# A change to a kernel

A Trainium2 kernel in raw Bass. Each change is traced through the code before it is run; then its result is given, and at the end why.

## The inputs

From the reference program:

~~~python
D_MODEL = 1024
BATCH = 1
SEQ = 256
DEPTH = 2
GRID_W = 64
CTX_LEN = 256
CONV_CH = 256
CONV_WIDTH = 31
NAT_HEADS = 4
NAT_HEAD_DIM = 64
NAT_W = NAT_HEADS * NAT_HEAD_DIM
NAT_KH = 8
NAT_KW = 16
FNET_GROUPS = 4
FNET_GROUP_DIM = 64
FNET_W = FNET_GROUPS * FNET_GROUP_DIM
GQA_Q_HEADS = 8
GQA_KV_HEADS = 2
GQA_HEAD_DIM = 64
GQA_Q_W = GQA_Q_HEADS * GQA_HEAD_DIM
GQA_KV_W = GQA_KV_HEADS * GQA_HEAD_DIM
GQA_WINDOW = 128
GQA_BLOCK = 128
ROPE_BASE = 10000.0
PEER_HEADS = 8
PEER_N_KEYS = 128
PEER_N_EXPERTS = PEER_N_KEYS * PEER_N_KEYS
PEER_TOPK = 16
PEER_D_KEY = 256
PEER_CHUNK = 128
N_BRANCH = 4
LN_EPS = 1e-5
NEG_INF = -1e30
DEEPNORM_ALPHA = (2 * DEPTH) ** 0.25
DEEPNORM_BETA = (8 * DEPTH) ** -0.25
IN_SIZES = (2 * CONV_CH, NAT_W, NAT_W, NAT_W, FNET_W, GQA_Q_W, GQA_KV_W, GQA_KV_W, N_BRANCH * D_MODEL)
IN_TOTAL = sum(IN_SIZES)
kernel_name = "hybrid_parallel_branch_peer_diffusion_block"
_drawn_inputs = setup_inputs
def setup_inputs(seed: int = 0) -> dict:
    key = jax.random.key(seed)
    ks = jax.random.split(key, 28)
    f32 = jnp.float32
    D = D_MODEL
    L = DEPTH
    def nrm(k, shape, s):
        return jax.random.normal(k, shape, f32) * s
    return {
        "x": nrm(ks[0], (BATCH, SEQ, D), 1.0),
        "c": nrm(ks[1], (BATCH, D), 1.0),
        "ctx": nrm(ks[2], (BATCH, CTX_LEN, D), 1.0),
        "c_ctx": nrm(ks[3], (D,), 1.0),
        "w_ada": nrm(ks[4], (L, D, 6 * D), D ** -0.5),
        "b_ada": nrm(ks[5], (L, 6 * D), 0.01),
        "w_in": nrm(ks[6], (L, D, IN_TOTAL), D ** -0.5),
        "b_in": nrm(ks[7], (L, IN_TOTAL), 0.01),
        "conv_w": nrm(ks[8], (L, CONV_WIDTH, CONV_CH), CONV_WIDTH ** -0.5),
        "conv_b": nrm(ks[9], (L, CONV_CH), 0.01),
        "conv_ln_g": 1.0 + nrm(ks[10], (L, CONV_CH), 0.1),
        "conv_ln_b": nrm(ks[11], (L, CONV_CH), 0.01),
        "nat_rpb": nrm(ks[12], (L, NAT_HEADS, 2 * NAT_KH - 1, 2 * NAT_KW - 1), 0.1),
        "gqa_sink": nrm(ks[13], (L, GQA_Q_HEADS), 1.0),
        "w_branch_a": nrm(ks[14], (L, CONV_CH, D), CONV_CH ** -0.5),
        "w_branch_b": nrm(ks[15], (L, NAT_W, D), NAT_W ** -0.5),
        "w_branch_c": nrm(ks[16], (L, FNET_W, D), FNET_W ** -0.5),
        "w_branch_d": nrm(ks[17], (L, GQA_Q_W, D), GQA_Q_W ** -0.5),
        "w_out": nrm(ks[18], (L, D, D), D ** -0.5 * DEEPNORM_BETA),
        "ln1_g": 1.0 + nrm(ks[19], (L, D), 0.1),
        "ln1_b": nrm(ks[20], (L, D), 0.01),
        "peer_wq": nrm(ks[21], (L, D, PEER_HEADS * PEER_D_KEY), D ** -0.5),
        "peer_k1": nrm(ks[22], (L, PEER_HEADS, PEER_N_KEYS, PEER_D_KEY // 2), (PEER_D_KEY // 2) ** -0.5),
        "peer_k2": nrm(ks[23], (L, PEER_HEADS, PEER_N_KEYS, PEER_D_KEY // 2), (PEER_D_KEY // 2) ** -0.5),
        "peer_u": nrm(ks[24], (L, PEER_N_EXPERTS, D), D ** -0.5),
        "peer_v": nrm(ks[25], (L, PEER_N_EXPERTS, D), DEEPNORM_BETA),
        "ln2_g": 1.0 + nrm(ks[26], (L, D), 0.1),
        "ln2_b": nrm(ks[27], (L, D), 0.01),
    }
def setup_inputs(seed=0):
    import zlib
    import numpy as np
    out = dict(_drawn_inputs(seed))
    spreads = {}
    factors = {'b_in': 4.754,
     'conv_b': 16.24,
     'conv_ln_b': 22.208,
     'nat_rpb': 5.342,
     'gqa_sink': 8.0,
     'ln2_b': 2.857}
    for name, (base, spread) in spreads.items():
        noise = np.random.default_rng([zlib.crc32(name.encode()), seed]).standard_normal(out[name].shape)
        drawn = base * np.exp(spread * noise) if base else spread * noise
        out[name] = __import__('jax').numpy.asarray(drawn.astype(out[name].dtype))
    for name, factor in factors.items():
        out[name] = (out[name] * factor).astype(out[name].dtype)
    return out
~~~

## The kernel

This version passes the check below. Parts that the changes do not touch are left out, as marked.

~~~python
import concourse.bass as bass
from concourse import mybir
from contextlib import ExitStack
F32 = mybir.dt.float32
BF16 = mybir.dt.bfloat16
U32 = mybir.dt.uint32
ALU = mybir.AluOpType
ACT = mybir.ActivationFunctionType
AX = mybir.AxisListType.X
D = 1024
P = 128
TOK = 256
TT = TOK // P
KD = D // P
DEPTH = 2
GRID_W = 64
ROWS = TOK // GRID_W
TAPS = 31
DH = 64
# ... lines 20 to 24 left out
HEADS, TOPK, NKEY = 8, 16, 128
# ... lines 26 to 32 left out
C_NV, C_GQ, C_GK, C_GV, C_GATE = 8, 12, 16, 17, 18
R_ADA, R_CB, R_CG, R_CLB, R_GQ, R_CW, R_L1, R_L2, R_END = 50, 98, 100, 102, 104, 108, 170, 186, 202
GRP = 4
# ... lines 36 to 39 left out
NW = 3
LEAD = 6
TILE = 2 * D
GATE_A = TILE + 4 * P
GATE_B = TILE + 6 * P
SLOT = GATE_B
# ... lines 46 to 48 left out
ROW_SLOTS = 6
LAT0, CTX0, LAT1 = 0, 1, 2
class Front:
    def __init__(self, layer, stream, units, own, tiles=tuple(range(TT)), weights=None):
        self.l, self.s, self.units, self.own, self.tiles, self.weights = layer, stream, units, own, tiles, weights
        self.t0, self.nt = tiles[0], len(tiles)
        self.cols = slice(self.t0 * P, (self.t0 + self.nt) * P)
class Back:
    def __init__(self, layer, stream, f, front, early, apart):
        self.l, self.s, self.f, self.front, self.early, self.apart = layer, stream, f, front, early, apart
# ... lines 59 to 74 left out
BL0 = Back(0, 0, LAT0, FL0, False, True)
# ... lines 76 to 126 left out
    def add(self, ins):
        self.n += 1
        ins.then_inc(self.sem, 1)
        return ins
    def wait(self):
        self.eng.wait_ge(self.sem, self.n)
    def link(self, ins):
        self.add(ins)
        self.wait()
# ... lines 136 to 138 left out
NORM_COUNTS = dict(stat=1, std=1, xn=TT)
TURN_COUNTS = dict(xnT=TT, u_ready=TT)
LN_COUNTS = {**NORM_COUNTS, **TURN_COUNTS}
CONV_COUNTS = dict(conv_done=1, cmean=1, csq=1, cvar=1, cstd=1, cnorm=1, ya=1)
# ... lines 143 to 153 stand in the diff
    if r.own:
        n["unit"] += 6
# ... lines 156 to 159 left out
def build(nc, x, ctx, ccols, cols_c, w_ada, w_rows, w_in, w_gate, w_out, w_q, w_key, b_in, nat_bias, gqa_sink, peer_uv0, peer_uv1,
          ident_c, wave_c, band_c, iota_c, strip_c, out):
    es = ExitStack()
    with es:
# ... lines 164 to 167 left out
        def part(of, at, shape, dt=F32):
# ... lines 169 to 181 left out
        uT = sb("uT", [P, KD, TOK])
        scratch = sb("scratch", [P, TT, D])
        W = sb("W", [P, NW, SLOT])
        X = sb("X", [P, 2, TT, D])
# ... lines 186 to 196 left out
        ident = sb("ident", [P, P])
# ... lines 198 to 202 left out
        cols = sb("cols", [P, DEPTH, R_END])
# ... lines 204 to 206 left out
        mod = sb("mod", [P, DEPTH, 2, 48])
        stage_c = sb("stage_c", [P, 2, 2 * P])
        gT = sb("gT", [P, 2, TOK])
        eT = sb("eT", [P, 2, TOK], U32)
# ... lines 211 to 218 left out
        mv = sb("mv", [P, TT, 2])
        sd = sb("sd", [P, TT])
# ... lines 221 to 239 left out
        mT = part(mix, 18 * TOK, [KD, TOK])
        oT = part(mix, 0, [KD, TOK])
        qT = part(mix, 0, [2, 4, TOK])
        segs = part(mix, TILE, [2, TT, 4 * NKEY])
        xtmp = mix[:, TILE:TILE + D]
# ... lines 245 to 256 left out
        isel_a = part(mix, 2 * TILE - 2 * HEADS * TOPK, [2, HEADS * TOPK])
# ... lines 258 to 271 left out
        ts = part(small, 1024, [HEADS, TOPK])
# ... lines 273 to 279 left out
        PS = es.enter_context(nc.psum_tensor("PS", [P, 8 * 512], F32))
        kept_gates = nc.dram_tensor("kept_gates", [KD, P, KEPT * TOK], F32, kind="Internal").ap()
        xrows = nc.dram_tensor("xrows", [3, TT, 2, GRP, NR, 3, D // 2], BF16, kind="Internal").ap()
        def bank(i, a=0, b=512):
            return PS[:, i * 512 + a:i * 512 + b]
        def two(i):
            return PS[:, i * 512:(i + 2) * 512]
# ... lines 287 to 308 left out
        mod_s = sem("mod_ready")
# ... lines 310 to 320 left out
            def at(self, n, v):
                return v + self.base.get(n, 0)
        at_of = {}
# ... lines 324 to 357 left out
        def mod_count(l, part_):
            return (1, 2)[part_] if l == 0 else 3
        def row_banks(f, tt):
            return (4, 4, 4) if f == LAT1 and tt == 0 else (2, 4, 2)
        def y_of(f, tt):
            return ysb[:, :] if tt == 0 else scratch[:, 1, :] if f == CTX0 else y_second
        def s_of(s, n, e):
            return bank((6 if s == 0 and n % 2 else 2) + e)
        def exp_of(s, n):
            if s:
                return part(scr, n % 3 * 2 * TOK, [2, TOK])
# ... lines 369 to 374 stand in the diff
        def _(sp):
            read_by, rows_asked = [], [0]
            def wtile(reader, value, *srcs):
                n = len(read_by)
                if n >= NW:
                    sp.wait_ge(*read_by[n - NW])
                read_by.append((reader, value))
                at = 0
                for src in srcs:
                    width = src.shape[-1]
                    sp.dma_start(W[:, n % NW, at:at + width], src).then_inc(w_land[n % NW], 16)
                    at += width
                return n % NW
            def rtile():
                n = rows_asked[0]
                if n == len(ROW_TILES):
                    return
                rows_asked[0] += 1
                if n >= ROW_SLOTS:
                    sp.wait_ge(row_done, n - ROW_SLOTS + 1)
                sp.dma_start(ring[:, n % ROW_SLOTS, :], w_rows[n]).then_inc(row_land[n % ROW_SLOTS], 16)
# ... lines 396 to 439 left out
            def back(b):
# ... lines 441 to 445 left out
                for j in range(KD):
                    if b.early:
                        merge_slot[j] = wtile(a["merged"], a.at("merged", 2 * j + 2), kept_gates[j],
                                              w_gate[l, j, :, TILE + 2 * P:GATE_A],
                                              w_gate[l, j, :, GATE_A + TILE + 2 * P:GATE_A + GATE_B])
                    else:
                        wtile(a["gate"], a.at("gate", 4 * j + 2), w_gate[l, j, :, 0:GATE_A])
                        if b is BL0:
# ... lines 454 to 463 stand in the diff
                if b.apart:
                    wtile(a["sc_ps"], a.at("sc_ps", 8), w_key[l])
# ... lines 466 to 468 left out
                for t in range(8):
                    wtile(a["wo"], a.at("wo", KD + 2 * t + 2), w_q[l, t])
                    if t == 2:
                        sp.wait_ge(a["xnT"], a.at("xnT", TT))
                        sp.dma_start(scr, w_key[l]).then_inc(a["kT_land"], 16)
            def early(b):
                a, before = at_of["early", b], at_of["back", BC0]
                sp.wait_ge(before["sel_s"], before.at("sel_s", 2 * TT))
# ... lines 477 to 480 left out
            def residual(f, tt):
                if f == LAT1:
                    a = at_of["residual", f]
                    sp.wait_ge(a["x_new"], a.at("x_new", tt + 1))
# ... lines 485 to 493 left out
        def _(pool):
# ... lines 495 to 506 left out
            def convolve(r):
# ... lines 508 to 514 left out
                for t in range(TAPS):
                    tap = cols[:, r.l, R_CW + 2 * t:R_CW + 2 * t + 2].unsqueeze(2).to_broadcast(both)
                    part_ = (sg, prod)[t % 2]
# ... lines 518 to 603 left out
            def residual(f, tt):
# ... lines 605 to 608 left out
            def ask(n):
                q, n = n // TOK, n % TOK
                f = ORDER[q]
# ... lines 612 to 625 stand in the diff
                                        bass.IndirectOffsetOnAxis(eT[:, f % 2, t:t + 1], 0)).then_inc(expert_land[slot], 16)
            def ask_ahead():
# ... lines 628 to 636 left out
        def _(pe):
            T = nc.tensor
            tiles, landed = [0], [0] * NW
            def arrived(transfers=1):
                n = tiles[0]
                tiles[0] += 1
                landed[n % NW] += 16 * transfers
                pe.wait_ge(w_land[n % NW], landed[n % NW])
                return n % NW
# ... lines 646 to 678 left out
            def row(at, col):
                for k in range(KD):
                    last = T.matmul(bank(at + k // 4, (k % 4) * P, (k % 4 + 1) * P),
                                    col[:, k:k + 1].to_broadcast([P, P]), ident[:, :], start=True, stop=True)
                return last
            front_slots = {}
            def front(r):
# ... lines 686 to 692 left out
                slot = None
# ... lines 694 to 698 left out
                for n, (kind, tile, blk, dst) in enumerate(r.units):
                    if r.weights:
                        slot = front_slots[tile]
                    elif not n or r.units[n - 1][1] != tile:
                        slot = front_slots[tile] = arrived()
# ... lines 704 to 733 left out
                dft, dftg, rot, _ = waves(r)
# ... lines 735 to 769 left out
            def gates(a):
                for j in range(KD):
                    at = 0
                    for g, kt in enumerate((2, 2, 2, 4)):
                        n = 4 * j + g
                        if g % 2 == 0:
                            slot = arrived()
# ... lines 777 to 791 left out
            def early(b):
# ... lines 793 to 795 left out
                for n in range(4 * KD):
                    g = n % 4
                    if g % 2 == 0:
                        slot = arrived()
# ... lines 800 to 817 left out
            def merge(a):
                for j in range(KD):
                    slot = arrived(3)
                    for m, (at, kt) in enumerate(((2, 2), (6, 4))):
# ... lines 822 to 824 left out
                        for k in range(kt):
                            w0 = KEPT * TOK + (2 * m + k) * P
                            last = T.matmul(bank(2 + n % 4, TOK, 2 * TOK), W[:, slot, w0:w0 + P], yb[:, at + k, :],
# ... lines 828 to 830 left out
            def turned(at, src):
                for k in range(KD):
                    last = T.transpose(bank(at + k // 4, (k % 4) * P, (k % 4 + 1) * P), src(k), ident[:, :])
# ... lines 834 to 855 stand in the diff
                                        start=(k == 0), stop=(k == KD - 1))
# ... lines 857 to 863 stand in the diff
                        pe.wait_ge(a["sc_s"], a.at("sc_s", n - 1))
                    for j in range(4):
# ... lines 866 to 868 left out
                for u in range(16):
                    unit(0, u)
                    if u and u % 4 == 0:
# ... lines 872 to 878 stand in the diff
                    if u == 0:
# ... lines 880 to 892 stand in the diff
                pe.wait_ge(a["sc_s"], a.at("sc_s", 8))
                for q in range(8):
                    if q == 7:
                        pe.wait_ge(a["sel"], a.at("sel", TT))
                        T.transpose(bank(5, 0, P), isel[:, 0, :], ident[:, :])
                        T.transpose(bank(5, P, 2 * P), ts[:, :, :].rearrange("p h k -> p (h k)"), ident[:, :])\
                            .then_inc(a["selT"], 1)
                        pe.wait_ge(a["sel_s"], a.at("sel_s", 2 * TT))
                    yield "sel"
                yield TILE_READY
                pe.wait_ge(a["xread"], a.at("xread", TT))
                yield "rows"
            def back(b):
                a, l, s = at_of["back", b], b.l, b.s
                nk = 4 if s == 0 else 2
                def scores(n):
# ... lines 909 to 912 left out
                    rows_ = [slice(e * DH, (e + 1) * DH) for e in range(2)]
# ... lines 914 to 959 left out
                if b.early:
                    pe.wait_ge(a["y"], a.at("y", len(JOBS)))
                    yield from merge(a)
                else:
                    yield from conv(a)
                    pe.wait_ge(a["y"], a.at("y", len(JOBS)))
# ... lines 966 to 971 stand in the diff
                        slot = arrived()
                    if n >= 4:
                        pe.wait_ge(a["wo_s"], a.at("wo_s", n - 3))
                    for k in range(KD):
                        last = T.matmul(bank(2 + n % 4, 0, TOK), W[:, slot, k * 2 * P + n % 2 * P:k * 2 * P + (n % 2 + 1) * P],
                                        mT[:, k, :], start=(k == 0), stop=(k == KD - 1))
                        if k == KD // 2 - 1:
                            yield "out"
# ... lines 980 to 988 stand in the diff
                                           oT[:, k, tt * P:(tt + 1) * P], ident[:, :])
                    last.then_inc(a["resT"], 1)
                    yield "sum"
                for q in range(2):
                    pe.wait_ge(a["rsum"], a.at("rsum", q + 1))
                    row(2 + 2 * q, cols[:, l, R_L1 + q * KD:R_L1 + (q + 1) * KD]).then_inc(a["rowp"], 1)
                yield "sum"
                yield "sum"
                pe.wait_ge(a["x_mid"], a.at("x_mid", TT))
                yield from transposes(a, a)
                for tt in range(TT):
                    pe.wait_ge(a["u_ready"], a.at("u_ready", tt + 1))
# ... lines 1001 to 1003 left out
                    last.then_inc(a["urow"], 1)
                    yield "rows"
                for u in range(21):
                    if u < 16:
                        if u % 2 == 0:
                            slot = arrived()
# ... lines 1010 to 1046 left out
            def residual(f, tt):
                a = at_of["residual", f]
                l, s = OF[f].l, OF[f].s
                r0, r1, r2 = row_banks(f, tt)
# ... lines 1051 to 1062 left out
            def experts():
                for q, f in enumerate(ORDER):
                    b = OF[f]
                    a = at_of["back", b]
                    def weigh(g):
# ... lines 1068 to 1071 left out
                        for h in range(2):
                            for k in range(GRP):
                                slot, _ = slot_of(q, g * GRP + k)
# ... lines 1075 to 1111 left out
        def _(act):
# ... lines 1113 to 1133 left out
            def spread(a, n, tiles, t0=0):
                act.wait_ge(a["stat"], a.at("stat", n + 1))
                A(sd[:, t0:t0 + tiles], mv[:, t0:t0 + tiles, 1:2].rearrange("p t a -> p (t a)"), ACT.Sqrt, bias=eps[:, 0:1])\
                    .then_inc(a["std"], 1)
# ... lines 1138 to 1147 left out
            def modulated(u_, l, s, tt, k, at, shift, scale):
                return A(u_[:, k, tt * P:(tt + 1) * P], bank(at + k // 4, (k % 4) * P, (k % 4 + 1) * P), ACT.Identity,
                         scale=mod[:, l, s, scale + k:scale + k + 1], bias=mod[:, l, s, shift + k:shift + k + 1])
# ... lines 1151 to 1212 left out
            def early(b):
                a, l = at_of["early", b], b.l
                yield from conv(a, l)
                for n in range(4 * KD):
# ... lines 1217 to 1227 left out
                    A(to, bank(2 + n % 4, 0, TOK), ACT.Tanh, scale=0.5,
                      bias=cols[:, l, C_GATE + g * KD + j:C_GATE + g * KD + j + 1]).then_inc(a["sig"], 1)
# ... lines 1230 to 1235 left out
            def merge():
                for n in range(2 * KD):
# ... lines 1238 to 1251 stand in the diff
                    if not tt and c >= 2:
                        act.wait_ge(a["top"], a.at("top", c - 1))
                    to = segs_b[:, 4 * c:4 * c + 4, :].rearrange("p g n -> p (g n)") if tt else segs_a[:, c % 2, :]
                    A(to, bank(4 + c % 2), ACT.Copy).then_inc(a["sc_s"], 1)
# ... lines 1256 to 1268 stand in the diff
                    if u == 6:
                        modulate_tile(1)
                    if u == 12:
                        rows_out(0)
                for u in range(16):
                    unit(1, u)
                    if u == 0:
# ... lines 1276 to 1283 stand in the diff
                for q in range(8):
                    if q == 7:
                        chosen(b, a, 1, 5)
                    yield "sel"
                yield TILE_READY
                rows_out(1)
                yield "rows"
            def stored(b, a, tt):
                to, last = xrows[b.f, tt], (GRP - 1) * NR
# ... lines 1293 to 1301 stand in the diff
            def back(b):
                a, l, s = at_of["back", b], b.l, b.s
# ... lines 1304 to 1314 left out
                def probs(n):
# ... lines 1316 to 1318 left out
                    if s == 0:
                        A(PT[:, 0:w], bank(4), ACT.Copy)
                        A(PT[:, w:2 * w], bank(0), ACT.Copy).then_inc(a["pts"], 1)
                    else:
                        A(PT[:, 0:2 * w], bank(4), ACT.Copy).then_inc(a["pts"], 1)
                def outputs(n):
                    br, c, qt = JOBS[n]
                    act.wait_ge(a["O"], a.at("O", n + 1))
                    A(yb[:, (2, 6)[br] + c, qt * P:(qt + 1) * P], bank(5, 0, P), ACT.Copy).then_inc(a["y"], 1)
# ... lines 1328 to 1336 left out
                if b.early:
                    yield from merge()
                else:
# ... lines 1340 to 1354 stand in the diff
                    yield "sum"
                yield from modulate(a, l, s, uT, 24, 32)
                for tt in range(TT):
                    yield "rows"
                for u in range(21):
                    yield "wq"
                    if u < 16:
                        act.wait_ge(a["wo"], a.at("wo", KD + u + 1))
                        A(qT[:, u // 4 % 2, u % 4, :], bank(2 + u % 2, 0, TOK), ACT.Copy).then_inc(a["wo_s"], 1)
# ... lines 1364 to 1367 left out
                    if u >= 4 and (u % 4 == 1 and u < 16 or u == 16):
# ... lines 1369 to 1371 left out
                        for tt in range(TT):
                            act.wait_ge(a["sc_ps"], a.at("sc_ps", 2 * c + tt + 1))
                            A(segs[:, c % 2, tt, :], bank(4 + tt), ACT.Copy).then_inc(a["sc_s"], 1)
# ... lines 1375 to 1380 left out
            def residual(f, tt):
# ... lines 1382 to 1422 left out
        def _(dve):
# ... lines 1424 to 1436 left out
            def spread(a, n, tiles, t0=0):
                dve.wait_ge(a["std"], a.at("std", n + 1))
                ch.link(V.reciprocal(sd[:, t0:t0 + tiles], sd[:, t0:t0 + tiles]))
            def normalised(dst, src, t):
                return V.tensor_scalar(dst, src, mv[:, t, 0:1], sd[:, t:t + 1], ALU.subtract, ALU.mult)
            def normed_rows(a, s, turn, tiles=tuple(range(TT))):
                stats([X[:, s, tt, :] for tt in tiles], a["stat"], tiles[0])
                spread(a, turn, len(tiles), tiles[0])
                for tt in tiles:
                    before = a.at("xnT", tt + 1 if a is at_of["norm", FL0] else tt + 1 - TT if len(tiles) == TT else 0)
# ... lines 1447 to 1459 left out
            def row_products():
                dve.wait_ge(crow_s, 2)
                for n, (l, i) in enumerate(ROW_TILES):
                    slot = n % ROW_SLOTS
# ... lines 1464 to 1635 left out
            def back(b):
# ... lines 1637 to 1641 left out
                def bounded(n):
# ... lines 1643 to 1664 left out
                    else:
                        V.tensor_scalar(st[:, q, 4:6], st[:, q, 2:4], -1.0, None, ALU.mult).then_inc(a["sm"], 1)
                def normed(n):
                    br, c, qt = JOBS[n]
                    q, d = n % 3, n % 2
                    dve.wait_ge(a["exp"], a.at("exp", n + 1))
                    if n >= 2:
                        dve.wait_ge(a["ptp"], a.at("ptp", n - 1))
                    if br:
                        ch.link(V.tensor_tensor(st[:, q, 6:8], st[:, q, 6:8], st[:, q, 8:10], ALU.add))
                    ch.link(V.reciprocal(st[:, q, 10:12], st[:, q, 6:8]))
                    for e in range(2):
                        last = V.tensor_scalar(stage_c[:, d, e * P:(e + 1) * P], ident[:, :], st[:, q, 10 + e:11 + e], None,
                                               ALU.mult)
                        if e:
                            last.then_inc(a["pn"], 1)
                        else:
                            ch.add(last)
                for n in range(len(JOBS) + 3):
                    if n < len(JOBS):
# ... lines 1685 to 1704 stand in the diff
                for tt in range(TT):
                    dve.wait_ge(a["resT"], a.at("resT", tt + 1))
                    V.scalar_tensor_tensor(scratch[:, tt, :], X[:, s, tt, :], ALPHA, two(2 + 2 * tt), ALU.mult, ALU.add)\
                        .then_inc(a["rsum"], 1)
# ... lines 1709 to 1721 stand in the diff
                for tt in range(TT):
                    rows_ = two(2 + 2 * tt)
                    dve.wait_ge(a["urow"], a.at("urow", tt + 1))
                    ch.link(V.tensor_copy(xs[:, tt, 0, :], rows_))
                    V.tensor_tensor(xtmp, rows_, xs[:, tt, 0, :], ALU.subtract).then_inc(a["xread"], 1)
                    dve.wait_ge(a["xread"], a.at("xread", tt + 1))
                    ch.link(V.tensor_copy(xs[:, tt, 1, :], xtmp))
                    ch.link(V.tensor_tensor(xtmp, xtmp, xs[:, tt, 1, :], ALU.subtract))
                    V.tensor_copy(xs[:, tt, 2, :], xtmp).then_inc(a["xsplit"], 1)
# ... lines 1731 to 1813 left out
            def joined(index):
                ch.link(V.scalar_tensor_tensor(index[:, 0, :], index[:, 0, :], float(NKEY), index[:, 1, :],
                                               ALU.mult, ALU.add))
            def bounded_pairs(a):
                ch.link(V.tensor_copy(hsum[:, 0, :], ts[:, :, 0:1].rearrange("p h k -> p (h k)")))
                V.tensor_tensor(ts[:, :, :], ts[:, :, :], hsum[:, 0, :].unsqueeze(2).to_broadcast([P, HEADS, TOPK]),
                                ALU.subtract).then_inc(a["tsub"], 1)
            def weighted(a, tt):
                dve.wait_ge(a["texp"], a.at("texp", tt + 1))
                ch.link(V.reduce_sum(hsum[:, 1, :], ts[:, :, :], AX))
                ch.link(V.reciprocal(hsum[:, 1, :], hsum[:, 1, :]))
                V.tensor_tensor(ts[:, :, :], ts[:, :, :], hsum[:, 1, :].unsqueeze(2).to_broadcast([P, HEADS, TOPK]),
                                ALU.mult).then_inc(a["sel"], 1)
            def apart(b, a):
                s = b.s
                def summed_row(tt):
                    dve.wait_ge(a["resT"], a.at("resT", tt + 1))
# ... lines 1831 to 1849 stand in the diff
                    dve.wait_ge(a["xread"], a.at("xread", tt + 1))
                    ch.link(V.tensor_copy(xs[:, tt, 1, :], spare))
                    ch.link(V.tensor_tensor(spare, spare, xs[:, tt, 1, :], ALU.subtract))
                    V.tensor_copy(xs[:, tt, 2, :], spare).then_inc(a["xsplit"], 1)
                    dve.wait_ge(a["xsplit"], a.at("xsplit", tt + 1))
# ... lines 1855 to 1867 stand in the diff
                for c in range(4):
                    dve.wait_ge(a["sc_s"], a.at("sc_s", c + 1))
                    for g in (4 * c, 4 * c + 2):
                        top16([(v16[:, g + e, :], i16[:, g + e, :], segs_a[:, c % 2, (g % 4 + e) * NKEY:(g % 4 + e + 1) * NKEY],
# ... lines 1872 to 1874 left out
                    top16([(ts[:, h, :], pos[:, h, :], cand_a[:, h, :], cand_rest_a[:, h % 2, :]) for h in (2 * c, 2 * c + 1)])
                bounded_pairs(a)
                ch.link(V.tensor_copy(i16f[:, 0:SEG, :], i16[:, 0:SEG, :]))
                decoded(0, HEADS, dec_a)
# ... lines 1879 to 1885 stand in the diff
                    if q % 2 == 0:
                        dve.wait_ge(a["sc_s"], a.at("sc_s", 4 + q // 2 + 1))
# ... lines 1888 to 1890 left out
                dve.wait_ge(a["selT"], a.at("selT", 1))
# ... lines 1892 to 1895 left out
            def residual(f, tt):
# ... lines 1897 to 1901 left out
                r0, r1, r2 = row_banks(f, tt)
                ch.link(V.tensor_tensor(y_of(f, tt), y_of(f, tt), two(r0), ALU.mult))
                V.scalar_tensor_tensor(y_of(f, tt), X[:, s, tt, :], ALPHA, y_of(f, tt), ALU.mult, ALU.add)\
                    .then_inc(a["y_mixed"], 1)
# ... lines 1906 to 1919 stand in the diff
                for q, f in enumerate(ORDER):
                    for n in range(TOK):
                        g, k = n // GRP, n % GRP
                        slot, landed = slot_of(q, n)
                        dve.wait_ge(expert_land[slot], landed)
# ... lines 1925 to 1930 left out
                        if k == GRP - 1:
# ... lines 1932 to 1937 left out
                            V.tensor_tensor(zcol[:, g % 2, :, NR - 1:NR].rearrange("p k a -> p (k a)"), ge[:, g % 2, :],
                                            gT[:, f % 2, at:at + (GRP - 1) * NR + 1:NR], ALU.mult).then_inc(w_s, 1)
# ... lines 1940 to 1956 left out
    both = np.stack([np.cos(w), np.sin(w)])
# ... lines 1958 to 1989 left out
def laid_out(inputs):
# ... lines 1991 to 1999 left out
    row, col = t // GRID_W, t % GRID_W
# ... lines 2001 to 2004 left out
    for l in range(DEPTH):
# ... lines 2006 to 2008 left out
        own = np.concatenate([w[:, 0:C_GQ * P], gq, w[:, C_GK * P:C_GATE * P]], axis=1)
# ... lines 2010 to 2013 left out
        rows = []
# ... lines 2015 to 2019 left out
        per["w_out"].append(tiles(inputs["w_out"][l], 2 * P))
# ... lines 2021 to 2034 left out
    both = np.concatenate([inputs["c"], inputs["c_ctx"][None]], axis=0)
# ... lines 2036 to 2054 left out
~~~

## The check

Each version is built for the chip and then run in the instruction-level simulator with its race detector on. The run must end, and the outputs must be finite and agree with the reference within bounds. A version can fail by a data race, a semaphore race, a deadlock, NaN or inf, wrong values, a read of memory that it has not written, or a refusal by the build. The simulator fills memory that was never written with NaN and refuses most reads of bytes that still belong to an earlier tile.

## Change 1, to the kernel above

~~~diff
--- before.py
+++ after.py
@@ -143,11 +143,11 @@
 EARLY_COUNTS = dict(CONV_COUNTS, gate=32, sig=32, half=2 * KD, part=KD)
 BACK_COUNTS = dict(S=12, sm=12, exp=12, pn=12, ptp=12, pts=12, O=12, y=12, gate=32, merged=32, macc=KD, wo=24, wo_s=24, resT=TT, rsum=TT, rowp=2,
                    x_mid=TT, urow=TT, xread=TT, xsplit=TT, xs0=48, xs1=48, kT_land=16, sc_ps=8, sc_s=8, top=4, tsub=TT,
-                   texp=TT, sel=TT, selT=TT, sel_s=2 * TT, **{**LN_COUNTS, "stat": 2, "std": 2})
+                   texp=TT, sel=TT, selT=TT, sel_s=2 * TT, idx=0, idxT=0, **{**LN_COUNTS, "stat": 2, "std": 2})
 RES_COUNTS = dict(stat=1, std=1, rows2=3, y_mixed=1, y_scaled=1, x_new=1)
 def back_counts(b):
     n = {**BACK_COUNTS, "gate": 16, "merged": 16} if b.early else {**BACK_COUNTS, **CONV_COUNTS, "sig": 32}
-    return {**n, "wo": KD + 32, "wo_s": KD + 32, "stat": 4, "std": 4, "kT_land": 0} if b.apart else n
+    return {**n, "wo": TT * KD + 32, "wo_s": TT * KD + 32, "stat": 4, "std": 4, "kT_land": 0, "idx": 1, "idxT": 1} if b.apart else n
 def front_counts(r):
     act = sum(u[0] in "TQ" for u in r.units)
     n = dict(xnT=r.nt, u_ready=r.nt, unit=len(r.units), unit_act=act, unit_dve=len(r.units) - act)
@@ -369,6 +369,8 @@
             return part(scr, n % 3 * D, [2, 2 * TOK]) if n % 3 < 2 else part(ysb, 0, [2, 2 * TOK])
         def x_bank(q, n):
             return 2 * (n % 2) if ORDER[q] == LAT1 and n >= P else 0
+        def out_bank(m):
+            return bank(m % (4 if m < KD else 2), 0, P)
         def query_pass(b):
             return 16 * ([c for c in OF.values() if c.apart].index(b) + 1)
         @block.sync
@@ -454,10 +456,10 @@
                             rtile()
                         wtile(a["gate"], a.at("gate", 4 * j + 4), w_gate[l, j, :, GATE_A:GATE_A + GATE_B])
                         if b is BL0:
-                            rtile()
-                            rtile()
-                for t in range(4):
-                    wtile(a["wo"], a.at("wo", 2 * t + 2), w_out[l, t])
+                            for _ in range(5 if j == 0 else 2):
+                                rtile()
+                for t in range(4 * TT if b.apart else 4):
+                    wtile(a["wo"], a.at("wo", 2 * t + 2), w_out[l, t % 4])
                     if b is BL0:
                         rtile()
                 assert rows_asked[0] == len(ROW_TILES)
@@ -612,14 +614,14 @@
                 b = OF[f]
                 a = at_of["back", b]
                 if n % P == 0:
-                    pool.wait_ge(a["sel_s"], a.at("sel_s", 2 * (n // P) + 2))
+                    pool.wait_ge(a["sel_s"], a.at("sel_s", 2 * (n // P) + 1))
                 whole = q * TOK + n
                 if whole == 0:
                     pool.wait_ge(row_done, len(ROW_TILES))
                 if whole >= SLOTS:
                     pool.wait_ge(weighed, (whole - SLOTS) // GRP + 1)
                 if b.apart and n < SLOTS:
-                    pool.wait_ge(a["wo"], a.at("wo", KD + 16 + 2 * n + 2))
+                    pool.wait_ge(a["wo"], a.at("wo", TT * KD + 16 + 2 * n + 2))
                 t = token(n // GRP, n % GRP)
                 slot, _ = slot_of(q, n)
                 pool.indirect_dma_start(ring[:, slot, :], None, (peer_uv0, peer_uv1)[b.l],
@@ -834,22 +836,39 @@
                 return last
             def apart(b, a):
                 l = b.l
-                turned(2, lambda k: oT[:, k, 0:P]).then_inc(a["resT"], 1)
+                base = TT * KD
+                slot = None
+                for m in range(base):
+                    tt, n = m // KD, m % KD
+                    if n % 2 == 0:
+                        slot = arrived()
+                    if m >= 4 and m != KD:
+                        pe.wait_ge(a["wo_s"], a.at("wo_s", m - (3 if m < KD else 1)))
+                    for k in range(KD):
+                        last = T.matmul(out_bank(m), W[:, slot, k * 2 * P + n % 2 * P:k * 2 * P + (n % 2 + 1) * P],
+                                        mT[:, k, tt * P:(tt + 1) * P], start=(k == 0), stop=(k == KD - 1))
+                    last.then_inc(a["wo"], 1)
+                    yield "out"
+                    if m == KD - 1:
+                        pe.wait_ge(a["wo_s"], a.at("wo_s", KD))
+                        turned(2, lambda k: oT[:, k, 0:P]).then_inc(a["resT"], 1)
+                        row(4, cols[:, l, R_L1:R_L1 + KD]).then_inc(a["rowp"], 1)
+                        row(6, cols[:, l, R_L1 + KD:R_L1 + 2 * KD]).then_inc(a["rowp"], 1)
+                    if m == KD + 4:
+                        pe.wait_ge(a["xn"], a.at("xn", 1))
+                        turned(2, lambda k: scratch[:, 0, k * P:(k + 1) * P]).then_inc(a["xnT"], 1)
+                pe.wait_ge(a["wo_s"], a.at("wo_s", base))
                 turned(0, lambda k: oT[:, k, P:TOK]).then_inc(a["resT"], 1)
-                row(4, cols[:, l, R_L1:R_L1 + KD]).then_inc(a["rowp"], 1)
-                row(6, cols[:, l, R_L1 + KD:R_L1 + 2 * KD]).then_inc(a["rowp"], 1)
-                pe.wait_ge(a["xn"], a.at("xn", 1))
-                turned(2, lambda k: scratch[:, 0, k * P:(k + 1) * P]).then_inc(a["xnT"], 1)
-                pe.wait_ge(a["rsum"], a.at("rsum", TT))
                 pe.wait_ge(a["u_ready"], a.at("u_ready", 1))
-                turned(0, lambda k: uT[:, k, 0:P]).then_inc(a["urow"], 1)
+                turned(2, lambda k: uT[:, k, 0:P]).then_inc(a["urow"], 1)
+                pe.wait_ge(a["xread"], a.at("xread", 1))
                 keys = part(W[:, arrived(), :], 0, [SEG, NKEY])
                 def unit(tt, u):
                     n = 16 * tt + u
                     if not tt and u % 2 == 0:
                         pe.wait_ge(query_land[u // 2], query_pass(b))
                     if n >= 2:
-                        pe.wait_ge(a["wo_s"], a.at("wo_s", KD + n - 1))
+                        pe.wait_ge(a["wo_s"], a.at("wo_s", base + n - 1))
                     for k in range(KD):
                         w0 = k * 2 * P + u % 2 * P
                         last = T.matmul(bank(2 + u % 2, 0, P), ring[:, u // 2, w0:w0 + P], uT[:, k, tt * P:(tt + 1) * P],
@@ -857,7 +876,7 @@
                     last.then_inc(a["wo"], 1)
                 def scores(tt, c):
                     n = 4 * tt + c
-                    pe.wait_ge(a["wo_s"], a.at("wo_s", KD + 16 * tt + 4 * c + 4))
+                    pe.wait_ge(a["wo_s"], a.at("wo_s", base + 16 * tt + 4 * c + 4))
                     if n == 0:
                         pe.wait_ge(a["x_mid"], a.at("x_mid", TT))
                     if n >= 2:
@@ -872,7 +891,6 @@
                         scores(0, u // 4 - 1)
                     if u == 6:
                         pe.wait_ge(a["xn"], a.at("xn", TT))
-                        pe.wait_ge(a["xread"], a.at("xread", 1))
                         turned(0, lambda k: scratch[:, 1, k * P:(k + 1) * P]).then_inc(a["xnT"], 1)
                 for u in range(16):
                     unit(1, u)
@@ -880,13 +898,14 @@
                         scores(0, 3)
                     if u and u % 4 == 0:
                         scores(1, u // 4 - 1)
+                pe.wait_ge(a["idx"], a.at("idx", 1))
+                T.transpose(bank(6, 0, P), isel_a[:, 0, :], ident[:, :]).then_inc(a["idxT"], 1)
                 scores(1, 3)
                 pe.wait_ge(a["u_ready"], a.at("u_ready", TT))
-                pe.wait_ge(a["wo_s"], a.at("wo_s", KD + 32))
+                pe.wait_ge(a["wo_s"], a.at("wo_s", base + 32))
                 turned(2, lambda k: uT[:, k, P:TOK]).then_inc(a["urow"], 1)
                 pe.wait_ge(a["sel"], a.at("sel", 1))
-                T.transpose(bank(6, 0, P), isel_a[:, 0, :], ident[:, :])
-                T.transpose(bank(6, P, 2 * P), ts[:, :, :].rearrange("p h k -> p (h k)"), ident[:, :]).then_inc(a["selT"], 1)
+                T.transpose(bank(7, 0, P), ts[:, :, :].rearrange("p h k -> p (h k)"), ident[:, :]).then_inc(a["selT"], 1)
                 yield TILE_READY
                 for q in range(LATE):
                     yield "late"
@@ -966,6 +985,9 @@
                     pe.wait_ge(a["ya"], a.at("ya", 1))
                     yield from gates(a)
                 pe.wait_ge(a["macc"], a.at("macc", KD))
+                if b.apart:
+                    yield from apart(b, a)
+                    return
                 slot = None
                 for n in range(KD):
                     if n % 2 == 0:
@@ -980,9 +1002,6 @@
                     last.then_inc(a["wo"], 1)
                     yield "out"
                 pe.wait_ge(a["wo_s"], a.at("wo_s", KD))
-                if b.apart:
-                    yield from apart(b, a)
-                    return
                 for tt in range(TT):
                     for k in range(KD):
                         last = T.transpose(bank(2 + 2 * tt + k // 4, (k % 4) * P, (k % 4 + 1) * P),
@@ -1238,14 +1257,16 @@
                     yield "gate"
             def apart(b, a):
                 l, s = b.l, b.s
-                def modulate_tile(tt):
-                    act.wait_ge(a["xnT"], a.at("xnT", tt + 1))
-                    for k in range(KD):
+                def modulate_tile(tt, part_=slice(0, KD)):
+                    if not part_.start:
+                        act.wait_ge(a["xnT"], a.at("xnT", tt + 1))
+                    for k in range(KD)[part_]:
                         last = modulated(uT, l, s, tt, k, 2 - 2 * tt, 24, 32)
-                    last.then_inc(a["u_ready"], 1)
+                    if part_.stop == KD:
+                        last.then_inc(a["u_ready"], 1)
                 def unit(tt, u):
                     n = 16 * tt + u
-                    act.wait_ge(a["wo"], a.at("wo", KD + n + 1))
+                    act.wait_ge(a["wo"], a.at("wo", TT * KD + n + 1))
                     A(qT[:, u // 4 % 2, u % 4, tt * P:(tt + 1) * P], bank(2 + u % 2, 0, P), ACT.Copy).then_inc(a["wo_s"], 1)
                 def scores(tt, c):
                     act.wait_ge(a["sc_ps"], a.at("sc_ps", 4 * tt + c + 1))
@@ -1256,13 +1277,23 @@
                 def rows_out(tt):
                     act.wait_ge(a["xsplit"], a.at("xsplit", tt + 1))
                     stored(b, a, tt)
-                spread(a, 0, 1, 0)
-                spread(a, 1, 1, 0)
-                spread(a, 2, 1, 1)
-                act.wait_ge(mod_s, mod_count(l, 1))
-                modulate_tile(0)
-                spread(a, 3, 1, 1)
+                for m in range(TT * KD):
+                    tt, n = m // KD, m % KD
+                    act.wait_ge(a["wo"], a.at("wo", m + 1))
+                    A(oT[:, n, tt * P:(tt + 1) * P], out_bank(m), ACT.Copy, scale=mod[:, l, s, 16 + n:17 + n])\
+                        .then_inc(a["wo_s"], 1)
+                    yield "out"
+                    if m == KD - 1:
+                        spread(a, 0, 1, 0)
+                    if m == KD + 1:
+                        spread(a, 1, 1, 0)
+                    if m in (KD + 4, KD + 5):
+                        modulate_tile(0, slice(4 * (m - KD - 4), 4 * (m - KD - 3)))
                 for u in range(16):
+                    if u == 2:
+                        spread(a, 2, 1, 1)
+                    if u == 5:
+                        spread(a, 3, 1, 1)
                     unit(0, u)
                     if u and u % 4 == 0:
                         scores(0, u // 4 - 1)
@@ -1276,8 +1307,13 @@
                         scores(0, 3)
                     if u and u % 4 == 0:
                         scores(1, u // 4 - 1)
+                    if u == 8:
+                        exponents(a, 0)
+                act.wait_ge(a["idxT"], a.at("idxT", 1))
+                A(eT[:, b.f % 2, 0:P], bank(6, 0, P), ACT.Copy).then_inc(a["sel_s"], 1)
                 scores(1, 3)
-                chosen(b, a, 0, 6)
+                act.wait_ge(a["selT"], a.at("selT", 1))
+                A(gT[:, b.f % 2, 0:P], bank(7, 0, P), ACT.Copy).then_inc(a["sel_s"], 1)
                 yield TILE_READY
                 for q in range(LATE):
                     yield "late"
@@ -1293,9 +1329,11 @@
                 act.dma_start(to[0].rearrange("k r q d -> (k r) q d"), xs[:, tt, :, 0:D // 2]).then_inc(a[f"xs{tt}"], 16)
                 act.dma_start(to[1, 1:GRP].rearrange("k r q d -> (k r) q d"), xs[0:last, tt, :, D // 2:D]).then_inc(a[f"xs{tt}"], 16)
                 act.dma_start(to[1, 0], xs[last:P, tt, :, D // 2:D]).then_inc(a[f"xs{tt}"], 16)
-            def chosen(b, a, tt, at):
+            def exponents(a, tt):
                 act.wait_ge(a["tsub"], a.at("tsub", tt + 1))
                 A(ts[:, :, :], ts[:, :, :], ACT.Exp).then_inc(a["texp"], 1)
+            def chosen(b, a, tt, at):
+                exponents(a, tt)
                 act.wait_ge(a["selT"], a.at("selT", tt + 1))
                 A(eT[:, b.f % 2, tt * P:(tt + 1) * P], bank(at, 0, P), ACT.Copy).then_inc(a["sel_s"], 1)
                 A(gT[:, b.f % 2, tt * P:(tt + 1) * P], bank(at, P, 2 * P), ACT.Copy).then_inc(a["sel_s"], 1)
@@ -1340,15 +1378,15 @@
                     yield from conv(a, l)
                     yield from gates(a, l)
                 act.wait_ge(mod_s, mod_count(l, 1))
+                if b.apart:
+                    yield from apart(b, a)
+                    return
                 for n in range(KD):
                     yield "out"
                     act.wait_ge(a["wo"], a.at("wo", n + 1))
                     A(oT[:, n, :], bank(2 + n % 4, 0, TOK), ACT.Copy, scale=mod[:, l, s, 16 + n:17 + n])\
                         .then_inc(a["wo_s"], 1)
                     yield "out"
-                if b.apart:
-                    yield from apart(b, a)
-                    return
                 for q in range(4):
                     if q == 2:
                         spread(a, 0, TT)
@@ -1685,20 +1723,20 @@
                         bounded(n)
                     if 1 <= n <= len(JOBS):
                         normed(n - 1)
+                    if b is BL0:
+                        next(rows)
                     yield "job"
                 if b.early:
                     yield from merge(a)
                 else:
                     yield from conv(a)
                     yield from gates(a, rows if b is BL0 else None)
+                    if b is BL0:
+                        for _ in rows:
+                            pass
                 for n in range(KD):
                     for half in range(2):
-                        if b is BL0:
-                            next(rows, None)
                         yield "out"
-                if b is BL0:
-                    for _ in rows:
-                        pass
                 if b.apart:
                     yield from apart(b, a)
                     return
@@ -1709,13 +1747,14 @@
                     yield "sum"
                 dve.wait_ge(a["rsum"], a.at("rsum", TT))
                 stats([scratch[:, tt, :] for tt in range(TT)], a["stat"])
+                dve.wait_ge(a["stat"], a.at("stat", 1))
                 spread(a, 0, TT)
                 for tt in range(TT):
-                    ch.link(normalised(scratch[:, tt, :], scratch[:, tt, :], tt))
                     dve.wait_ge(a["rowp"], a.at("rowp", 1))
-                    ch.link(V.tensor_tensor(scratch[:, tt, :], scratch[:, tt, :], two(2), ALU.mult))
+                    ch.link(V.scalar_tensor_tensor(scratch[:, tt, :], scratch[:, tt, :], mv[:, tt, 0:1], two(2), ALU.subtract, ALU.mult))
                     dve.wait_ge(a["rowp"], a.at("rowp", 2))
-                    V.tensor_tensor(X[:, s, tt, :], scratch[:, tt, :], two(4), ALU.add).then_inc(a["x_mid"], 1)
+                    V.scalar_tensor_tensor(X[:, s, tt, :], scratch[:, tt, :], sd[:, tt:tt + 1], two(4), ALU.mult, ALU.add)\
+                        .then_inc(a["x_mid"], 1)
                     dve.wait_ge(a["x_mid"], a.at("x_mid", tt + 1))
                     yield "sum"
                 yield from normed_rows(a, s, 1)
@@ -1831,19 +1870,20 @@
                     V.scalar_tensor_tensor(scratch[:, tt, :], X[:, s, tt, :], ALPHA, two(2 - 2 * tt), ALU.mult, ALU.add)\
                         .then_inc(a["rsum"], 1)
                 def middle(tt):
+                    dve.wait_ge(a["rowp"], a.at("rowp", 1))
+                    dve.wait_ge(a["stat"], a.at("stat", 2 * tt + 1))
+                    ch.add(V.scalar_tensor_tensor(scratch[:, tt, :], scratch[:, tt, :], mv[:, tt, 0:1], two(4), ALU.subtract, ALU.mult))
                     spread(a, 2 * tt, 1, tt)
-                    ch.link(normalised(scratch[:, tt, :], scratch[:, tt, :], tt))
-                    dve.wait_ge(a["rowp"], a.at("rowp", 1))
-                    ch.link(V.tensor_tensor(scratch[:, tt, :], scratch[:, tt, :], two(4), ALU.mult))
                     dve.wait_ge(a["rowp"], a.at("rowp", 2))
-                    V.tensor_tensor(X[:, s, tt, :], scratch[:, tt, :], two(6), ALU.add).then_inc(a["x_mid"], 1)
+                    V.scalar_tensor_tensor(X[:, s, tt, :], scratch[:, tt, :], sd[:, tt:tt + 1], two(6), ALU.mult, ALU.add)\
+                        .then_inc(a["x_mid"], 1)
                     dve.wait_ge(a["x_mid"], a.at("x_mid", tt + 1))
                     stats([X[:, s, tt, :]], a["stat"], tt)
                 def normed(tt):
                     spread(a, 2 * tt + 1, 1, tt)
                     normalised(scratch[:, tt, :], X[:, s, tt, :], tt).then_inc(a["xn"], 1)
                 def split(tt):
-                    rows_, spare = (two(2), xtmp) if tt else (two(0), scratch[:, 0, :])
+                    rows_, spare = two(2), xtmp if tt else scratch[:, 0, :]
                     dve.wait_ge(a["urow"], a.at("urow", tt + 1))
                     ch.link(V.tensor_copy(xs[:, tt, 0, :], rows_))
                     V.tensor_tensor(spare, rows_, xs[:, tt, 0, :], ALU.subtract).then_inc(a["xread"], 1)
@@ -1855,13 +1895,13 @@
                 summed_row(0)
                 dve.wait_ge(a["rsum"], a.at("rsum", 1))
                 stats([scratch[:, 0, :]], a["stat"], 0)
+                middle(0)
+                normed(0)
                 summed_row(1)
-                middle(0)
+                split(0)
                 dve.wait_ge(a["rsum"], a.at("rsum", TT))
                 stats([scratch[:, 1, :]], a["stat"], 1)
-                normed(0)
                 middle(1)
-                split(0)
                 normed(1)
                 if b is BL0:
                     ch.link(V.tensor_copy(iota_b[:, :], iota[:, :]))
@@ -1879,7 +1919,8 @@
                 for h0 in (0, HEADS // 2):
                     for e in range(2):
                         picked(0, h0, HEADS // 2, e, hot_a, isel_a)
-                joined(isel_a)
+                V.scalar_tensor_tensor(isel_a[:, 0, :], isel_a[:, 0, :], float(NKEY), isel_a[:, 1, :], ALU.mult, ALU.add)\
+                    .then_inc(a["idx"], 1)
                 weighted(a, 0)
                 yield TILE_READY
                 for q in range(LATE):
@@ -1906,14 +1947,15 @@
                 dve.wait_ge(a["y_mixed"], a.at("y_mixed", tt + 1))
                 yield "res"
                 stats([y_of(f, tt)], a["stat"])
-                spread(at_of["residual", f, tt], 0, 1)
-                ch.link(normalised(y_of(f, tt), y_of(f, tt), 0))
                 yield "res"
+                own = at_of["residual", f, tt]
+                dve.wait_ge(a["stat"], own.at("stat", 1))
                 dve.wait_ge(a["rows2"], a.at("rows2", 3 * tt + 2))
-                V.tensor_tensor(y_of(f, tt), y_of(f, tt), two(r1), ALU.mult).then_inc(a["y_scaled"], 1)
+                V.scalar_tensor_tensor(y_of(f, tt), y_of(f, tt), mv[:, 0, 0:1], two(r1), ALU.subtract, ALU.mult).then_inc(a["y_scaled"], 1)
+                spread(own, 0, 1)
                 dve.wait_ge(a["y_scaled"], a.at("y_scaled", tt + 1))
                 dve.wait_ge(a["rows2"], a.at("rows2", 3 * tt + 3))
-                V.tensor_tensor(X[:, s, tt, :], y_of(f, tt), two(r2), ALU.add).then_inc(a["x_new"], 1)
+                V.scalar_tensor_tensor(X[:, s, tt, :], y_of(f, tt), sd[:, 0:1], two(r2), ALU.mult, ALU.add).then_inc(a["x_new"], 1)
                 dve.wait_ge(a["x_new"], a.at("x_new", tt + 1))
                 yield "res"
             def experts():
~~~

### Trace

1. The hunks in order.
   - Counts: `idx`, `idxT` added; `wo`/`wo_s` become 16+32 for apart.
   - `out_bank`: banks 0..3, then 0..1.
   - SP: five `rtile` calls at j=0; eight `w_out` tiles with `t % 4`.
   - Pool: waits `sel_s` 2t+1 and the `wo` base 16.
   - PE `apart`: projection per token tile, `turned`/`row` inside it, early `idxT` transpose, `ts` in bank 7.
   - ACT: matching evacuation, split `modulate_tile`, early `exponents`.
   - DVE: `next(rows)` moved into jobs; normalisation refactored with `scalar_tensor_tensor`; `split(0)` reads `two(2)`; `joined` becomes an `idx` increment; residual likewise.

2. Counts. Apart issues 16 projections and 32 units, so `wo` and `wo_s` are 48 = TT*KD+32. `sel_s` stays at four. `stat` and `std` stay at four. `idx` and `idxT` rise once.

3. Output banks. m=0..3 fill banks 0..3. Gate readers are behind `macc` KD; the bank 0 `pts` read precedes ACT's `y` increments, for which PE waits. m=4 waits `wo_s` 1, m=7 waits 4. After m=7 comes `wo_s` 8. m=8 skips its wait because bank 0 last held m=4, already evacuated. m=9 waits 8, m=10 waits 9 (bank 0, m=8), m=15 waits 14. No write meets an unread result.

4. W slots. Tile t is read at m=2t and 2t+1 and released at `wo` 2t+2. The column slice `n % 2 * P` with n=m%8 and source `t % 4` agree on the second pass. The key tile follows, as does `arrived()`.

5. Does the middle of the projection deadlock? ACT after m=7 waits `stat` 1. DVE needs `resT` 1, issued by PE right after m=7. `middle(0)` needs both `rowp`, issued there too, and `std` 1. ACT then does m=8, 9 and waits `stat` 2, which DVE gives after `x_mid` 1. PE after m=12 waits `xn` 1, needing `std` 2; ACT gives that before m=10. ACT's `modulate_tile` at m=12 takes `slice(0, 4)` and at m=13 `slice(4, 8)`, whose stop equals KD, so `u_ready` rises once. It closes.

6. Banks 2,3: `turned(2, oT)` is read by `summed_row(0)`, then rewritten after `xn` 1, modulated by ACT, rewritten after `u_ready` 1, read by `split(0)`. PE then waits `xread` 1 before unit 0 writes bank 2. Banks 0,1: `resT` 2 is read by `summed_row(1)`; the rewrite at u=6 waits `xn` 2, later on DVE. The removed `xread` wait there guarded a read that now lies in banks 2,3.

7. `mT` lives at mix 4608..6656 until m=15. `split(0)` writes `xs` only after `urow` 1, which PE issues after m=15. `oT` columns 0:P are transposed while ACT writes columns P:2P: disjoint. `qT` overlays `oT` only after both `resT` transposes.

8. Tile 1 statistics. ACT `spread(a, 2)` at u=2 waits `stat` 3, coming after `split(0)`, whose last need is `urow` 1. PE `scores(0, 0)` waits `x_mid` 2, which needs `std` 3: given before ACT unit 2. `spread(a, 3)` at u=5 waits `stat` 4, and `xn` 2 at PE u=6 follows. ACT u=6 gets `xnT` 2. No cycle.

9. Normalisation: (x−mean)·g then ·(1/sd)+b equals the old expression. In `middle`, the first instruction is `ch.add`, then `spread` links the reciprocal, whose wait counts both, so both `scratch` and `sd` are ready. `mv` is covered by the new `stat` wait. Each has one PSUM tensor, legal on VectorE. `sd[:, 0]` is rewritten by ACT only after `stat` 2, itself after the `x_mid` wait.

10. Index transpose: DVE raises `idx` after tile 0's picks, which need `sc_s` 4, met by `scores(0, 3)` near unit(1,0). PE waits after unit(1,15). ACT's `exponents` at u=8 needs `tsub` 1, also from DVE alone. ACT then waits `idxT` before `scores(1, 3)`; PE issued `idxT` first. Bank 6 and bank 7 were freed by `x_mid` 2; ACT's bank 6 read and PE's bank 7 write differ in bank.

11. Pool's `sel_s` 1 covers `eT`, but is `gT` still ordered before DVE's product? That chain previously ran through `expert_land`. The product also reads `ge`, the activation output. The Trainium skill's GELU path is ScalarE, and its PSUM page states the ScalarE queue is strict FIFO; a `ge` wait would therefore follow the `gT` copy issued before `TILE_READY`. The exact wait line is left out. For tile 1, `chosen` increments `eT` first, giving 3.

12. Ring reuse: unit (1, 2n+1) is number 16+16+2n+2 of `wo`, matching Pool's wait.

13. Row tiles. SP's `w_out` t=7 waits tile 4's reader, `wo` 10. PE reaches m=9 with `wo_s` 8, needing ACT's `mod_s` but no DVE statistics, so DVE's drain before the projection can receive every remaining tile. `mod_s` for layer 0 precedes layer 1's rows by `mod_count`. During jobs, before PE reads a gate tile, SP can pass gate tiles 0, 1 and 2, giving 1+5+1=7 row requests beyond earlier ones. Fifteen `next(rows)` calls run there. How many were asked earlier, how many tiles one `next` consumes, and what buffer the products use are left out, so neither a stall nor an alias follows.

14. Residual: `mv[:, 0]` now lives across one more `yield "res"`. What DVE interleaves there is left out; `experts()` as printed touches no `mv`. `sd` is made and used between yields. Where `row_banks` gives `r2` the bank of `r1`, `y_scaled` still precedes the PE rewrite of `r2`.

15. Yields: PE, ACT and DVE each give sixteen "out" in apart, as before.

16. No fault follows from the printed lines. The riskiest new access is the `gT` read after Pool's weaker wait, closed by ACT's FIFO order ahead of `ge`; next comes the row stream during jobs, eased by the extra requests at j=0. The forecast is a pass, with the unseen row generator as the main doubt.

Verdict before the run: it passes the check (chance of passing: 73 in 100).

### Result

The version passed the check. It also gave the right result on a Trainium2 chip.

## Why change 1 passed

A near version failed with a data race:

~~~text
PsumBankConflict: PSUM bank conflict (core 0): Activation READ(PS) and the earlier PE WRITE(PS) both use PSUM bank 0, partitions 0-31, and nothing orders them: the earlier instruction is PE instruction #951 and engine Activation is only synchronized with PE instructions through #941.
Prior Instruction I-5042 :  PE Matmult out=[dt.float32@PS_set+128:[[4096, 128], [1, 128]]] in=[dt.float32@mix_set+4864:[[8192, 128], [1, 128]], dt.float32@W_set+5888:[[8448, 128], [1, 128]]] start_tensor_calc=False stop_tensor_calc=False tile_size=(128, 128) tile_position=(0, 0) 
[cut]
~~~

From that version to this one (the hunks that bear on the fault; 2 others are left out):

~~~diff
--- before.py
+++ after.py
@@ -371,5 +371,5 @@
             return 2 * (n % 2) if ORDER[q] == LAT1 and n >= P else 0
         def out_bank(m):
-            return bank(m % 2, m // 2 % 2 * P, m // 2 % 2 * P + P)
+            return bank(m % (4 if m < KD else 2), 0, P)
         def query_pass(b):
             return 16 * ([c for c in OF.values() if c.apart].index(b) + 1)
@@ -843,6 +843,6 @@
                     if n % 2 == 0:
                         slot = arrived()
-                    if m >= 4:
-                        pe.wait_ge(a["wo_s"], a.at("wo_s", m - 3))
+                    if m >= 4 and m != KD:
+                        pe.wait_ge(a["wo_s"], a.at("wo_s", m - (3 if m < KD else 1)))
                     for k in range(KD):
                         last = T.matmul(out_bank(m), W[:, slot, k * 2 * P + n % 2 * P:k * 2 * P + (n % 2 + 1) * P],
@@ -906,5 +906,5 @@
                 turned(2, lambda k: uT[:, k, P:TOK]).then_inc(a["urow"], 1)
                 pe.wait_ge(a["sel"], a.at("sel", 1))
-                T.transpose(bank(6, P, 2 * P), ts[:, :, :].rearrange("p h k -> p (h k)"), ident[:, :]).then_inc(a["selT"], 1)
+                T.transpose(bank(7, 0, P), ts[:, :, :].rearrange("p h k -> p (h k)"), ident[:, :]).then_inc(a["selT"], 1)
                 yield TILE_READY
                 for q in range(LATE):
@@ -1312,5 +1314,5 @@
                 scores(1, 3)
                 act.wait_ge(a["selT"], a.at("selT", 1))
-                A(gT[:, b.f % 2, 0:P], bank(6, P, 2 * P), ACT.Copy).then_inc(a["sel_s"], 1)
+                A(gT[:, b.f % 2, 0:P], bank(7, 0, P), ACT.Copy).then_inc(a["sel_s"], 1)
                 yield TILE_READY
                 for q in range(LATE):
~~~

The tightest place is the reuse of a PSUM bank between PE's projection and ACT's copy. The near version had `bank(m % 2, m // 2 % 2 * P, ...)`, so m=0 and m=2 shared bank 0 in different columns, and `m - 3` held PE back only for the same columns. The message names this. `PS_set+128` is bank 0's second column group. `mix_set+4864` is 4608+256, so k=1 of token tile 0, and the write belongs to m=2 or m=6. PE #951 is ten after #941, which likely ends the projection ACT was copying, two earlier (m=0 or m=4). The rule, from the message and the PSUM page, is that a bank and quadrant conflict even at different columns.

Now `m % (4 if m < KD else 2)` gives m=0..3 a bank each. m=4..7 wait `wo_s` m−3, the copy of m−4. m=9..15 wait m−1, the copy of m−2. m=8 needs no wait, since `wo_s` KD was awaited after m=7.

The same rule applies to `idxT`. ACT's copy from `bank(6, 0, P)` is not ordered with PE's `ts` transpose, as `sel` depends only on the earlier `exponents`. `bank(7, 0, P)` keeps them apart. With bank 6 alone changed back: not run.

The trace in hindsight. The forecast was right. Step 3 decided it, with step 10 for banks 6 and 7. Recounted: m=4 waits 1, m=7 waits 4, m=9 waits 8, m=10 waits 9, m=15 waits 14, all as the code has them. Steps 11, 13 and 14 rested on left-out lines: the wait before `ge`, the row generator, and the work interleaved at `yield "res"`. The pass settles those doubts for the simulator; the separate chip run gave the right result. Step 3 checked bank numbers, though it did not name the column-sharing hazard that the near version met.

To carry over. When a change packs or moves PSUM outputs that one engine writes while another copies earlier ones, match each wait against the last unread result anywhere in that bank and quadrant, not just in the same columns.
